# Widening three of the seven block products per gate/up pair: hi and lo token halves streamed together, with the PSUM halves summed afterwards

A Trainium2 kernel in raw Bass, reviewed for correctness before it was run.

## The reference

~~~python
import math
import jax, jax.numpy as jnp
from jax import lax
import numpy as np
D_MODEL = 1024
BATCH = 1
SEQ = 512
DEPTH = 1
HEAD_DIM = 64
N_MOBA_HEADS = 6
N_FOX_HEADS = 6
CONV_CH = 256
MOBA_W = N_MOBA_HEADS * HEAD_DIM
FOX_W = N_FOX_HEADS * HEAD_DIM
MIX_W = MOBA_W + FOX_W + CONV_CH
SPLIT_SIZES = [MOBA_W, MOBA_W, MOBA_W, FOX_W, FOX_W, FOX_W, N_FOX_HEADS, CONV_CH, CONV_CH, CONV_CH]
IN_W = int(sum(SPLIT_SIZES))
SPLIT_IDX = [int(v) for v in np.cumsum(SPLIT_SIZES)[:-1]]
MOBA_BLOCK = 256
MOBA_TOPK = 3
MOBA_Q_CHUNK = 32
FOX_Q_BLOCK = 128
CONV_WIDTH = 3
REL_BUCKETS = 32
REL_MAX_DIST = 128
D_FF = -(-8 * D_MODEL // (3 * 256)) * 256
RMS_EPS = 1e-6
kernel_name = "hybrid_moba_fox_shortconv_block"
def rms_norm(x, g):
    xf = x.astype(jnp.float32)
    y = xf * lax.rsqrt(jnp.mean(xf * xf, axis=-1, keepdims=True) + RMS_EPS)
    return (y * g.astype(jnp.float32)).astype(x.dtype)
def t5_bucket(dist):
    max_exact = REL_BUCKETS // 2
    n = jnp.maximum(dist, 0)
    nf = jnp.maximum(n, 1).astype(jnp.float32)
    large = max_exact + (jnp.log(nf / max_exact) / math.log(REL_MAX_DIST / max_exact)
                         * (REL_BUCKETS - max_exact)).astype(jnp.int32)
    large = jnp.minimum(large, REL_BUCKETS - 1)
    return jnp.where(n < max_exact, n, large)
def moba_attention(q, k, v, rel_bias):
    B, H, S, Dh = q.shape
    nb = -(-S // MOBA_BLOCK)
    pad = nb * MOBA_BLOCK - S
    kp = jnp.pad(k, ((0, 0), (0, 0), (0, pad), (0, 0)))
    vp = jnp.pad(v, ((0, 0), (0, 0), (0, pad), (0, 0)))
    kb = kp.reshape(B, H, nb, MOBA_BLOCK, Dh)
    vb = vp.reshape(B, H, nb, MOBA_BLOCK, Dh)
    kmean = jnp.mean(kb.astype(jnp.float32), axis=3)
    topk = min(MOBA_TOPK, nb)
    scale = Dh ** -0.5
    rb = rel_bias.astype(jnp.float32)
    rb_t = rb.T
    b_idx = jnp.arange(B)[:, None, None, None]
    h_idx = jnp.arange(H)[None, :, None, None]
    offs = jnp.arange(MOBA_BLOCK)
    C = MOBA_Q_CHUNK
    nC = S // C
    q_chunks = q.reshape(B, H, nC, C, Dh).transpose(2, 0, 1, 3, 4)
    def chunk(args):
        qc, c = args
        t = c * C + jnp.arange(C)
        own = (c * C) // MOBA_BLOCK
        gate = jnp.einsum('bhcd,bhnd->bhcn', qc.astype(jnp.float32), kmean)
        gate = jnp.where(jnp.arange(nb) < own, gate, -jnp.inf)
        _, sel = lax.top_k(gate, topk)
        sel_ok = jnp.arange(topk) < own
        kg = kb[b_idx, h_idx, sel]
        vg = vb[b_idx, h_idx, sel]
        kpos = sel[..., None] * MOBA_BLOCK + offs
        lg = jnp.einsum('bhcd,bhcjpd->bhcjp', qc, kg).astype(jnp.float32) * scale
        lg = lg + rb_t[h_idx[..., None], t5_bucket(t[None, None, :, None, None] - kpos)]
        lg = jnp.where(sel_ok[:, None], lg, -jnp.inf)
        ko = lax.dynamic_slice_in_dim(kp, own * MOBA_BLOCK, MOBA_BLOCK, axis=2)
        vo = lax.dynamic_slice_in_dim(vp, own * MOBA_BLOCK, MOBA_BLOCK, axis=2)
        dist = t[:, None] - (own * MOBA_BLOCK + offs)[None, :]
        lo = jnp.einsum('bhcd,bhpd->bhcp', qc, ko).astype(jnp.float32) * scale
        lo = lo + jnp.transpose(rb[t5_bucket(dist)], (2, 0, 1))
        lo = jnp.where(dist >= 0, lo, -jnp.inf)
        logits = jnp.concatenate([lo, lg.reshape(B, H, C, topk * MOBA_BLOCK)], axis=-1)
        p = jax.nn.softmax(logits, axis=-1).astype(v.dtype)
        po = p[..., :MOBA_BLOCK]
        pg = p[..., MOBA_BLOCK:].reshape(B, H, C, topk, MOBA_BLOCK)
        return (jnp.einsum('bhcp,bhpd->bhcd', po, vo)
                + jnp.einsum('bhcjp,bhcjpd->bhcd', pg, vg))
    out = lax.map(chunk, (q_chunks, jnp.arange(nC)))
    return out.transpose(1, 2, 0, 3, 4).reshape(B, H, S, Dh)
def forgetting_attention(q, k, v, log_f):
    B, H, S, Dh = q.shape
    scale = Dh ** -0.5
    cum = lax.cumsum(log_f, axis=2)
    nQ = S // FOX_Q_BLOCK
    qb = q.reshape(B, H, nQ, FOX_Q_BLOCK, Dh).transpose(2, 0, 1, 3, 4)
    cb = cum.reshape(B, H, nQ, FOX_Q_BLOCK).transpose(2, 0, 1, 3)
    kpos = jnp.arange(S)
    def blk(args):
        qi, ci, i = args
        t = i * FOX_Q_BLOCK + jnp.arange(FOX_Q_BLOCK)
        lg = (jnp.einsum('bhqd,bhsd->bhqs', qi, k).astype(jnp.float32) * scale
              + ci[..., None] - cum[:, :, None, :])
        lg = jnp.where(kpos[None, :] <= t[:, None], lg, -jnp.inf)
        p = jax.nn.softmax(lg, axis=-1).astype(v.dtype)
        return jnp.einsum('bhqs,bhsd->bhqd', p, v)
    out = lax.map(blk, (qb, cb, jnp.arange(nQ)))
    return out.transpose(1, 2, 0, 3, 4).reshape(B, H, S, Dh)
def short_conv_mixer(gate_b, gate_c, h, conv_w):
    u = gate_c * h
    y = lax.conv_general_dilated(u, conv_w[:, None, :].astype(u.dtype), window_strides=(1,),
                                 padding=[(CONV_WIDTH - 1, 0)],
                                 dimension_numbers=('NWC', 'WIO', 'NWC'),
                                 feature_group_count=CONV_CH)
    return gate_b * y
def hybrid_layer(x, w_in, b_f, conv_w, w_out, rel_bias, g_pre_mix, g_post_mix,
                 g_pre_ffn, g_post_ffn, w_gate, w_up, w_down):
    B, S, _ = x.shape
    hn = rms_norm(x, g_pre_mix)
    proj = hn @ w_in
    mq, mk, mv, fq, fk, fv, f_logit, cvb, cvc, cvh = jnp.split(proj, SPLIT_IDX, axis=-1)
    def heads(t, n):
        return t.reshape(B, S, n, HEAD_DIM).transpose(0, 2, 1, 3)
    def merge(o):
        return o.transpose(0, 2, 1, 3).reshape(B, S, -1)
    moba = moba_attention(heads(mq, N_MOBA_HEADS), heads(mk, N_MOBA_HEADS),
                          heads(mv, N_MOBA_HEADS), rel_bias)
    log_f = jax.nn.log_sigmoid((f_logit + b_f).astype(jnp.float32)).transpose(0, 2, 1)
    fox = forgetting_attention(heads(fq, N_FOX_HEADS), heads(fk, N_FOX_HEADS),
                               heads(fv, N_FOX_HEADS), log_f)
    conv = short_conv_mixer(cvb, cvc, cvh, conv_w)
    mixed = jnp.concatenate([merge(moba), merge(fox), conv], axis=-1) @ w_out
    x = x + rms_norm(mixed, g_post_mix)
    h2 = rms_norm(x, g_pre_ffn)
    ff = (jax.nn.silu(h2 @ w_gate) * (h2 @ w_up)) @ w_down
    return x + rms_norm(ff, g_post_ffn)
def setup_inputs(seed: int = 0) -> dict:
    key = jax.random.key(seed)
    ks = jax.random.split(key, 14)
    f32 = jnp.float32
    nrm = lambda k, shape, s: (jax.random.normal(k, shape, f32) * s).astype(f32)
    return {
        "x": nrm(ks[0], (BATCH, SEQ, D_MODEL), 1.0),
        "w_in": nrm(ks[1], (DEPTH, D_MODEL, IN_W), D_MODEL ** -0.5),
        "b_f": 2.0 + nrm(ks[2], (DEPTH, N_FOX_HEADS), 0.1),
        "conv_w": nrm(ks[3], (DEPTH, CONV_WIDTH, CONV_CH), CONV_WIDTH ** -0.5),
        "w_out": nrm(ks[4], (DEPTH, MIX_W, D_MODEL), MIX_W ** -0.5),
        "rel_bias": nrm(ks[5], (REL_BUCKETS, N_MOBA_HEADS), 0.5),
        "g_pre_mix": 1.0 + nrm(ks[6], (DEPTH, D_MODEL), 0.05),
        "g_post_mix": 1.0 + nrm(ks[7], (DEPTH, D_MODEL), 0.05),
        "g_pre_ffn": 1.0 + nrm(ks[8], (DEPTH, D_MODEL), 0.05),
        "g_post_ffn": 1.0 + nrm(ks[9], (DEPTH, D_MODEL), 0.05),
        "w_gate": nrm(ks[10], (DEPTH, D_MODEL, D_FF), D_MODEL ** -0.5),
        "w_up": nrm(ks[11], (DEPTH, D_MODEL, D_FF), D_MODEL ** -0.5),
        "w_down": nrm(ks[12], (DEPTH, D_FF, D_MODEL), D_FF ** -0.5),
    }
def reference(x, w_in, b_f, conv_w, w_out, rel_bias, g_pre_mix, g_post_mix,
              g_pre_ffn, g_post_ffn, w_gate, w_up, w_down):
    for l in range(DEPTH):
        x = hybrid_layer(x, w_in[l], b_f[l], conv_w[l], w_out[l], rel_bias,
                         g_pre_mix[l], g_post_mix[l], g_pre_ffn[l], g_post_ffn[l],
                         w_gate[l], w_up[l], w_down[l])
    return x
_drawn_inputs = setup_inputs
def setup_inputs(seed=0):
    import zlib
    import numpy as np
    out = dict(_drawn_inputs(seed))
    spreads = {}
    factors = {'b_f': 18.787}
    for name, (base, spread) in spreads.items():
        noise = np.random.default_rng([zlib.crc32(name.encode()), seed]).standard_normal(out[name].shape)
        drawn = base * np.exp(spread * noise) if base else spread * noise
        out[name] = __import__('jax').numpy.asarray(drawn.astype(out[name].dtype))
    for name, factor in factors.items():
        out[name] = (out[name] * factor).astype(out[name].dtype)
    return out
~~~

## The kernel before

This version passed the check below.

Parts that the change does not touch are left out, as marked.

~~~python
from contextlib import ExitStack
import concourse.bass as bass
from concourse import mybir
ALU = mybir.AluOpType
ACT = mybir.ActivationFunctionType
F32 = mybir.dt.float32
F32R = mybir.dt.float32r
BF16 = mybir.dt.bfloat16
P = 128
SEQ = 512
D = 1024
TT = SEQ // P
KT = D // P
DH = 64
N_MOBA = 6
N_FOX = 6
PAIRS = (N_MOBA + N_FOX) // 2
MOBA_PAIRS = N_MOBA // 2
CONV_CH = 256
D_FF = 2816
FT = D_FF // P
MOBA_W = N_MOBA * DH
FOX_W = N_FOX * DH
EPS = 1e-6
SCALE = DH ** -0.5
MASKED = -1.0e30
BUCKETS = 32
REL = 640
LO_COL = 32
U_WOUT = 24
U_GU = U_WOUT + KT
U_DOWN = U_GU + 2 * FT
WOUT_ORDER = [6, 0, 1, 2, 3, 4, 7, 5]
RAW = 4
DK = FT // 2
DOWN_PRODUCTS = 7
DOWN_GROUPS = ((3, 5), (5, 7), (7, 9), (9, 11), (0, 2), (2, 3))
DG = len(DOWN_GROUPS)
DOWN_SPLITS = DOWN_PRODUCTS * DG
DSLOTS = 4
A_BANK, B_BANK, C_BANK = 0, 2, 4
DOWN_CHAIN = ((A_BANK, True), (B_BANK, True), (C_BANK, True), (A_BANK, False), (C_BANK, False), (A_BANK, False),
              (A_BANK, False))
DOWN_SOURCE = (("x", "in", 1), ("y", "in", 1), ("x", "added", 1), ("x", "added", 2), ("y", "in", 2), ("y", "added", 1),
               ("x", "added", 3))
TAIL_GROUP = 2
DOWN_PARTS = (slice(0, 6), slice(6, DK))
PLAIN = 2
SP_PAIRS = FT - PLAIN
LAST_Q = SP_PAIRS - 1
HALF = SEQ // 2
HK = KT // 2
# ... lines 53 to 57 left out
SBANKS = ((0, 1, 4, 5), (2, 3, 6, 7))
PROJ = (0, 1)
SBANK = (2, 3)
TBANK = (4, 5)
OBANK = 6
VTBANK = 7
XT_BANKS = (2, 3, 4, 5, 6, 7, 2, 3)
WARM = (16, 1, 2, 0)
MIX_BANKS = (2, 0, 2, 0)
GU_BANKS = ((6, 7), (2, 3))
STEPS = 8 * PAIRS
def group(p, j):
    return j if p == 0 else 4 + 3 * (p - 1) + j
F_GROUP = 3
CONV_GROUP = group(PAIRS, 0)
GROUPS = CONV_GROUP + 6
WOUT_SLOT = ("ext0", 0, 1, 2, 3, "ext1", "ext2", "ext3")
# ... lines 75 to 86 left out
def has_hi(G):
    return G != F_GROUP and G < CONV_GROUP and (G if G < 3 else G - 4) % 3 != 2
def finished(g):
    if g < 0:
# ... lines 91 to 104 left out
def hybrid_block(nc, x, w_in_units, w_f, b_f, conv_w, w_out, rel_bias, bucket_onehot, g_pre_mix, g_post_mix,
                 g_pre_ffn, g_post_ffn, w_gate_units, w_up_units, w_down, out):
    rel_rows = nc.dram_tensor("rel_rows", (N_MOBA, REL), F32, kind="Internal")
    cum_rows = nc.dram_tensor("cum_rows", (N_FOX, SEQ), F32, kind="Internal")
    x1_rows = nc.dram_tensor("x1_rows", (SEQ, D), F32, kind="Internal")
    with ExitStack() as ctx:
        def sem(name):
            return ctx.enter_context(nc.semaphore(name))
        base = (nc.sbuf_base + 63) // 64 * 64
        KB = 1024
        def at(name, offset, shape, dt=F32):
            return nc.alloc_sbuf_tensor_at(name, shape, dt, offset=base + offset)
        o = 0
        x_sb = at("x_sb", o, [P, TT, D])
        h2_f = [at(f"h2_f{t}", o + 4 * KB * t, [P, KT, P]) for t in range(TT)]; o += 16 * KB
        hn_hi = at("hn_hi", o, [P, KT, SEQ], F32R)
        hn_lo = at("hn_lo", o + 16 * KB, [P, KT, SEQ], F32R)
        sp_s1, sp_v6, sp_v67, sp_g2 = (at(name, o + (2 * k + 1) * KB, [P, HALF])
                                       for k, name in enumerate(("sp_s1", "sp_v6", "sp_v67", "sp_g2")))
        o += 32 * KB
        cat_hi = at("cat_hi", o, [P, KT, SEQ], F32R)
        cat_lo = at("cat_lo", o + 16 * KB, [P, KT, SEQ], F32R)
        tok_hi = at("tok_hi", o, [P, 4, HK, HALF], F32R)
        tok_f = at("tok_f", o + 16 * KB, [P, 4, HK, HALF])
        tok_lo = at("tok_lo", o + 16 * KB, [P, 4, HK, HALF], F32R)
        o += 32 * KB
        raw = [at(f"raw{n}", o + 4 * KB * n, [P, KT, P]) for n in range(RAW)]; o += 4 * KB * RAW
        w_hi = [at(f"w_hi{n}", o + 8 * KB * n, [P, KT, P], F32R) for n in range(4)]
        w_lo = [at(f"w_lo{n}", o + 8 * KB * n + 4 * KB, [P, KT, P], F32R) for n in range(4)]; o += 32 * KB
        a = o
        v_hl = [at("v_hl0", a, [P, TT, 2, P], F32R), at("v_hl1", a + 56 * KB, [P, TT, 2, P], F32R)]
        o_sum = at("o_sum", a + 60 * KB, [P, SEQ])
        vT = at("vT", a + 6 * KB, [P, SEQ])
        logits = at("logits", a + 8 * KB, [P, 2, SEQ])
        probs = [at("probs0", a + 12 * KB, [P, SEQ]), at("probs1", a + 14 * KB, [P, SEQ])]
        pT_hi = at("pT_hi", a + 16 * KB, [P, TT, SEQ], F32R)
        pT_lo = at("pT_lo", a + 24 * KB, [P, TT, SEQ], F32R)
        xn = at("xn", a + 16 * KB, [P, TT, D])
        squares = at("squares", a, [P, D])
# ... lines 144 to 162 left out
        act = at("act", a, [P, FT, SEQ])
        silu_g = at("silu_g", a + 59 * KB, [P, 2, SEQ])
        form_hi = [at("form_hi0", 96 * KB, [P, 7, HK, P], F32R), at("form_hi1", 0, [P, 7, HK, P], F32R)]
        form_lo = [at("form_lo0", a + 44 * KB, [P, 7, HK, P], F32R), at("form_lo1", 112 * KB, [P, 7, HK, P], F32R)]
# ... lines 167 to 211 left out
        bank = ctx.enter_context(nc.psum_tensor("bank", [P, 8, SEQ], F32))
# ... lines 213 to 276 left out
        up_done = sem("up_done")
        silu_done = sem("silu_done")
        act_done = sem("act_done")
        down_in = {"x": [sem(f"down_x_in{g}") for g in range(DG)], "y": [sem(f"down_y_in{g}") for g in range(DG)]}
# ... lines 281 to 294 left out
        half_eps_done = sem("half_eps_done")
        half_scaled = sem("half_scaled")
        y_done = sem("y_done")
        x1_out = [sem(f"x1_out{t}") for t in range(TT)]
        x1_back = sem("x1_back")
        h2_f_done = sem("h2_f_done")
        tok_sum = sem("tok_sum")
        tok_hi_done = sem("tok_hi_done")
        tok_lo_done = sem("tok_lo_done")
        form_sum = sem("form_sum")
        form_rest_sum = sem("form_rest_sum")
        form_hi_done = sem("form_hi_done")
        form_lo_done = sem("form_lo_done")
        prod = sem("prod")
        s1_done = sem("s1_done")
        post = sem("post")
        SQ1, SQ2, SQ3, SQ4 = range(4)
        def norm_no(n, t):
            return {SQ1: t + 1, SQ2: TT + 2 * t + 1, SQ3: TT + 2 * t + 2, SQ4: 3 * TT + t + 1}[n]
        def down_block(f_half, n_half, g):
            k0, k1 = DOWN_GROUPS[g]
            return w_down[P * (DK * f_half + k0):P * (DK * f_half + k1),
                          SEQ * n_half:SEQ * (n_half + 1)].rearrange("(k p) n -> p k n", p=P)
        def down_raw(s):
            n, g = divmod(s, DG)
            which, by, count = DOWN_SOURCE[n]
            k0, k1 = DOWN_GROUPS[g]
            return ((down_x, down_y)[which == "y"][:, k0:k1, :], (down_in if by == "in" else down_added)[which][g],
                    16 * count)
        def down_form(n):
            first, second = slice(0, HALF), slice(HALF, SEQ)
            if n == 0:
                return act[:, 0:DK, first]
            if n == 1:
                return act[:, DK:FT, first]
            if n == 6:
                return act[:, DK:FT, second]
            return down_s[:, :, :]
        def raw_count(q):
            return 16 * ((U_GU + 2 * PLAIN + 2 * q) // RAW + 1)
        def halves_of(u):
            return raw[u][:, :, :].rearrange("p (h k) n -> p h k n", h=2)
        def split_slot(u):
            if U_WOUT <= u < U_GU:
                slot = WOUT_SLOT[u - U_WOUT]
                if isinstance(slot, int):
                    return w_hi[slot], w_lo[slot]
                return ext_hi[int(slot[3])], ext_lo[int(slot[3])]
            if U_GU <= u < U_GU + 2:
                return fst_hi[u - U_GU], fst_lo[u - U_GU]
# ... lines 345 to 347 left out
        def _(sp):
# ... lines 349 to 377 left out
            def load_down(which, f_half, n_half, g):
                k0, k1 = DOWN_GROUPS[g]
                dst = (down_x, down_y)[which == "y"]
                sp.dma_start(dst[:, k0:k1, :], down_block(f_half, n_half, g)).then_inc(down_in[which][g], 16)
            for g in range(DG):
                if g % 2 == 0 and g < 4:
                    sp.wait_ge(form_lo_done, 4 * (SP_PAIRS - 1 + g // 2))
                if g == 4:
                    sp.wait_ge(prod, 7 * SP_PAIRS)
                load_down("x", 0, 0, g)
            for g in range(DG):
# ... lines 389 to 406 left out
        def _(pool):
# ... lines 408 to 488 left out
            def weight_sums(par, read):
# ... lines 490 to 493 left out
                a21, a22 = up[:, 0:HK, :], up[:, HK:KT, :]
                nc.gpsimd.tensor_tensor(sum_f[:, 0, :, :], a21, a22, ALU.add).then_inc(form_sum, 1)
                nc.gpsimd.tensor_tensor(sum_f[:, 2, :, :], a11, a21, ALU.subtract).then_inc(form_sum, 1)
            pool.wait_ge(mix_done, TT)
# ... lines 498 to 525 left out
        def _(act_e):
            def split(u, value=None):
                hi, _ = split_slot(u)
                v = u if value is None else value
                act_e.wait_ge(raw_in[u % RAW], 16 * (v // RAW + 1) if value is None else value)
                nc.scalar.copy(hi[:, :, :], raw[u % RAW][:, :, :]).then_inc(hi_done, 1)
            def sum_squares(n, t, src, junk):
                nc.scalar.activation(junk, src, ACT.Square, accum_out=sumsq[:, n, t:t + 1]).then_inc(sq_done, 1)
# ... lines 534 to 551 left out
            act_e.wait_ge(consts_done, 4)
            nc.scalar.copy(wf_hl[:, :, 0:N_FOX], wf_raw[:, :, :]).then_inc(wf_hi_done, 1)
            split(3)
            def evac_hi(G):
# ... lines 556 to 582 left out
            def evac_o_top(head):
                act_e.wait_ge(pv_done, head + 1)
                if head >= 1:
                    act_e.wait_ge(o_summed, head)
                nc.scalar.copy(o_top[:, :], bank[DH:P, OBANK, :]).then_inc(o_top_done, 1)
            def evac_o(p):
                act_e.wait_ge(o_summed, 2 * p + 2)
                nc.scalar.copy(cat_hi[:, p, :], o_sum[:, :]).then_inc(o_hi, 1)
            def forget_log():
                act_e.wait_ge(f_z_done, 2)
# ... lines 593 to 600 left out
            for g in range(STEPS + 2):
# ... lines 602 to 632 left out
                if g - 8 * (PAIRS - 1) in conv_hi_at:
                    c = conv_hi_at[g - 8 * (PAIRS - 1)]
                    act_e.wait_ge(proj_read, CONV_GROUP + 3 * c + 3)
                    nc.scalar.copy(cat_hi[:, 6 + c, :], conv_o[:, :]).then_inc(conv_hi, 1)
            split(U_WOUT + 6)
            act_e.wait_ge(conv_step, 8)
# ... lines 639 to 645 left out
            def evac_h2(t):
                for b in range(2):
                    act_e.wait_ge(h2T_done, 2 * t + b + 1)
                    src = bank[:, TBANK[b], :].rearrange("p (k q) -> p k q", q=P)
                    nc.scalar.copy(hn_hi[:, 4 * b:4 * b + 4, P * t:P * (t + 1)], src).then_inc(h2_hi, 1)
                    if b == 0:
                        act_e.wait_ge(x1_out[t], 16)
                    nc.scalar.copy(h2_f[t][:, 4 * b:4 * b + 4, :], src).then_inc(h2_f_done, 1)
            for t in range(TT):
                if t == TT - 1:
# ... lines 656 to 666 left out
            def silu(f, par):
                act_e.wait_ge(gate_done, f + 1)
                nc.scalar.activation(silu_g[:, par, :], bank[:, GU_BANKS[par][0], :], ACT.Silu).then_inc(silu_done, 1)
            def down_hi(s):
                src, sem_in, count = down_raw(s)
                act_e.wait_ge(sem_in, count)
                if s >= DSLOTS:
                    act_e.wait_ge(dw_used, s - DSLOTS + 1)
                k0, k1 = DOWN_GROUPS[s % DG]
                nc.scalar.copy(dw_hi[s % DSLOTS][:, 0:k1 - k0, :], src).then_inc(dw_hi_done, 1)
            def down_form_hi(n):
                if n == 1:
# ... lines 679 to 681 left out
                if n >= 2:
                    act_e.wait_ge(dw_used, DG * (n - 1))
                nc.scalar.copy(da_hi[n % 2][:, :, :], down_form(n)).then_inc(da_hi_done, 1)
            def keep(n, dst):
                b = DOWN_CHAIN[n][0]
                act_e.wait_ge(dw_used, DG * (n + 1))
                nc.scalar.copy(dst[:, :, :], bank[:, b:b + 2, :]).then_inc(kept, 1)
            def gate_hi(par, read, used):
                if used is not None:
                    act_e.wait_ge(prod, used)
                act_e.wait_ge(raw_in[2 * par], read)
                nc.scalar.copy(form_hi[par][:, A11:A12 + 1, :, :], halves_of(2 * par)).then_inc(form_hi_done, 1)
            def sum_hi(par, first, count):
                if first == S3:
                    act_e.wait_ge(form_sum, count)
                act_e.wait_ge(form_rest_sum, count - (first == S1))
                nc.scalar.copy(form_hi[par][:, first:first + 2, :, :], sum_f[:, first - S1:first - S1 + 2, :, :]
                               ).then_inc(form_hi_done, 1)
            def up_hi(par, read):
                act_e.wait_ge(raw_in[2 * par + 1], read)
                nc.scalar.copy(form_hi[par][:, A22, :, :], raw[2 * par + 1][:, HK:KT, :]).then_inc(form_hi_done, 1)
            def silu_second(q, par):
                act_e.wait_ge(post, q * 5 + (C12 + 1))
                nc.scalar.activation(silu_g[:, par, HALF:SEQ], sp_g2[:, :], ACT.Silu).then_inc(silu_done, 1)
            def keep_p1(q, par):
                act_e.wait_ge(prod, q * 7 + (P1 + 1))
                if not isinstance(q, int) or q >= 1:
                    act_e.wait_ge(post, q * 5 + (V6 + 1 - 5))
                nc.scalar.copy(sp_s1[:, :], bank[:, SBANKS[par][0], 0:HALF]).then_inc(s1_done, 1)
            def silu_first(q, par):
                act_e.wait_ge(prod, q * 7 + (P2 + 1))
                act_e.wait_ge(act_done, q + 1)
                nc.scalar.activation(silu_g[:, par, 0:HALF], bank[:, SBANKS[par][0], 0:HALF], ACT.Silu
                                     ).then_inc(silu_done, 1)
            def forms(q, par, head=True, tail=True):
                read = raw_count(q) if isinstance(q, int) else q * 8 + (raw_count(par) - 8 * par)
                if head:
                    gate_hi(par, read, None if isinstance(q, int) and q < 2 else (q - 1) * 7)
                if tail:
                    sum_hi(par, S1, q * 2 + 2)
                    sum_hi(par, S3, q * 2 + 2)
                    up_hi(par, read)
            forms(0, 0)
            act_e.wait_ge(tok_sum, 8)
            for n in (T2, T3, T1, T4):
                nc.scalar.copy(tok_hi[:, n, :, :], tok_f[:, n, :, :]).then_inc(tok_hi_done, 1)
            for f in range(PLAIN):
                silu(f, f)
            def turn(q, par):
                more = not isinstance(q, int) or q < LAST_Q
                if more:
                    if isinstance(q, int) and q == 0:
                        act_e.wait_ge(h2_lo, 2 * TT)
                        act_e.wait_ge(up_done, PLAIN)
                    forms(q + 1, 1 - par, tail=False)
                else:
                    act_e.wait_ge(prod, 7 * LAST_Q)
                if not isinstance(q, int) or q >= 1:
                    silu_second(q - 1, 1 - par)
                keep_p1(q, par)
                if more:
                    forms(q + 1, 1 - par, head=False)
                else:
                    down_form_hi(0)
                    act_e.wait_ge(form_lo_done, 4 * SP_PAIRS)
                    down_hi(0)
                    down_hi(1)
# ... lines 749 to 756 left out
            silu_second(LAST_Q, LAST_Q % 2)
            act_e.wait_ge(prod, 7 * SP_PAIRS)
            keep_at = {DG + 4: (0, c11), 3 * DG + 4: (2, c22), 4 * DG + 4: (3, c12)}
            for s in range(2, 4 * DG):
# ... lines 761 to 799 left out
        def _(dve):
# ... lines 801 to 831 left out
            def conv_tail(G):
# ... lines 833 to 839 left out
                elif m == 1:
# ... lines 841 to 847 left out
                    for n, tap in enumerate((1, 0)):
                        dve.wait_ge(conv_step, 4 * c + 2 + n)
                        nc.vector.scalar_tensor_tensor(out=conv_y[:, :], in0=conv_u[:, tap:tap + SEQ],
                                                       scalar=conv_w_c[:, c, tap:tap + 1], in1=conv_y[:, :],
                                                       op0=ALU.mult, op1=ALU.add).then_inc(conv_step, 1)
                else:
                    dve.wait_ge(conv_step, 4 * c + 4)
# ... lines 855 to 909 left out
            def sum_o(head):
# ... lines 911 to 914 left out
                nc.vector.tensor_tensor(o_sum[DH * h:DH * (h + 1), :], bank[0:DH, OBANK, :], o_top[:, :],
                                        ALU.add).then_inc(o_summed, 1)
            def evac_o(p):
                dve.wait_ge(o_hi, p + 1)
# ... lines 919 to 1004 left out
            for t in range(TT):
# ... lines 1006 to 1023 left out
                dve.wait_ge(mix_normed, t + 1)
                nc.vector.tensor_tensor(x_sb[:, t, :], x_sb[:, t, :], y, ALU.add).then_inc(x1_done, 1)
                if t == TT - 1:
                    token_sum(2)
# ... lines 1028 to 1035 left out
            def gated(f):
                dve.wait_ge(silu_done, f + 1)
                dve.wait_ge(up_done, f + 1)
                nc.vector.tensor_tensor(act[:, f, :], bank[:, GU_BANKS[f][1], :], silu_g[:, f, :], ALU.mult
                                        ).then_inc(act_done, 1)
            def form_rest(q, par, part):
                dve.wait_ge(form_hi_done, q * 4 + (part + 1))
                if part == H1:
                    src, sl = halves_of(2 * par), slice(A11, A12 + 1)
                elif part == H2:
                    src, sl = halves_of(2 * par + 1)[:, 1:2, :, :], slice(A22, A22 + 1)
                else:
                    first = S1 if part == H3A else S3
                    src, sl = sum_f[:, first - S1:first - S1 + 2, :, :], slice(first, first + 2)
                nc.vector.tensor_tensor(form_lo[par][:, sl, :, :], src, form_hi[par][:, sl, :, :], ALU.subtract
                                        ).then_inc(form_lo_done, 1)
            def second_sum(q, par):
                dve.wait_ge(form_sum, q * 2 + 1)
                nc.vector.tensor_tensor(sum_f[:, 1, :, :], sum_f[:, 0, :, :], raw[2 * par][:, 0:HK, :], ALU.subtract
                                        ).then_inc(form_rest_sum, 1)
            def fourth_sum(q, par):
                dve.wait_ge(raw_in[2 * par], raw_count(q) if isinstance(q, int) else
                            q * 8 + (raw_count(par) - 8 * par))
                dve.wait_ge(form_rest_sum, q * 2 + 1)
                nc.vector.tensor_tensor(sum_f[:, 3, :, :], raw[2 * par][:, HK:KT, :], sum_f[:, 1, :, :], ALU.subtract
                                        ).then_inc(form_rest_sum, 1)
            def gate_second(q, par):
                dve.wait_ge(prod, q * 7 + (P3 + 1))
                dve.wait_ge(post, q * 5 + (V6 + 1))
                if not isinstance(q, int) or q >= 1:
                    dve.wait_ge(silu_done, q * 2 + PLAIN)
                nc.vector.tensor_tensor(sp_g2[:, :], bank[:, SBANKS[par][3], 0:HALF], sp_v6[:, :], ALU.add
                                        ).then_inc(post, 1)
            def product_of(q, par):
                dve.wait_ge(post, q * 5 + (C21 + 1))
                dve.wait_ge(silu_done, q * 2 + (PLAIN + 2))
                dst = act[:, q + PLAIN, :] if isinstance(q, int) else \
                    act[:, bass.ds(q + PLAIN, 1), :].rearrange("p o n -> p (o n)")
                nc.vector.tensor_tensor(dst, up_sb[:, par, :], silu_g[:, par, :], ALU.mult).then_inc(act_done, 1)
            def sum_v6(q, par):
                dve.wait_ge(s1_done, q + 1)
                dve.wait_ge(prod, q * 7 + (P6 + 1))
                nc.vector.tensor_tensor(sp_v6[:, :], bank[:, SBANKS[par][1], 0:HALF], sp_s1[:, :], ALU.add
                                        ).then_inc(post, 1)
            def sum_v67(q, par):
                dve.wait_ge(prod, q * 7 + (P7 + 1))
                dve.wait_ge(post, q * 5 + (V6 + 1))
                nc.vector.tensor_tensor(sp_v67[:, :], bank[:, SBANKS[par][2], 0:HALF], sp_v6[:, :], ALU.add
                                        ).then_inc(post, 1)
            def up_second(q, par):
                dve.wait_ge(prod, q * 7 + (P5 + 1))
                dve.wait_ge(post, q * 5 + (V67 + 1))
                nc.vector.tensor_tensor(up_sb[:, par, HALF:SEQ], bank[:, SBANKS[par][3], 0:HALF], sp_v67[:, :],
                                        ALU.add).then_inc(post, 1)
            def up_first(q, par):
                dve.wait_ge(prod, q * 7 + (P4 + 1))
                nc.vector.tensor_tensor(up_sb[:, par, 0:HALF], bank[:, SBANKS[par][2], 0:HALF], sp_v6[:, :],
                                        ALU.add).then_inc(post, 1)
            def down_lo(s):
                k0, k1 = DOWN_GROUPS[s % DG]
                src, _, _ = down_raw(s)
                dve.wait_ge(dw_hi_done, s + 1)
                nc.vector.tensor_tensor(dw_lo[s % DSLOTS][:, 0:k1 - k0, :], src, dw_hi[s % DSLOTS][:, 0:k1 - k0, :],
                                        ALU.subtract).then_inc(dw_lo_done, 1)
            def down_form_lo(n, part):
# ... lines 1101 to 1104 left out
            def down_sums(n, part):
                k = DOWN_PARTS[part]
                a11, a12 = act[:, 0:DK, 0:HALF], act[:, DK:FT, 0:HALF]
                a21, a22 = act[:, 0:DK, HALF:SEQ], act[:, DK:FT, HALF:SEQ]
                if n >= 3:
                    dve.wait_ge(down_sum, 2 * (n - 2))
# ... lines 1111 to 1113 left out
                in0, in1, op = {2: (a21, a22, ALU.subtract), 3: (down_s[:, :, :], a11, ALU.subtract),
                                4: (down_s[:, :, :], a12, ALU.add), 5: (a11, a21, ALU.subtract)}[n]
                nc.vector.tensor_tensor(down_s[:, k, :], in0[:, k, :], in1[:, k, :], op).then_inc(down_sum, 1)
            def join(n, dst, from_bank_first, op, kept_no):
# ... lines 1118 to 1128 left out
            for part in (H3A, H3B, H2):
                form_rest(0, 0, part)
            for m, n in enumerate((T2, T3, T1, T4)):
                dve.wait_ge(tok_hi_done, m + 1)
                nc.vector.tensor_tensor(tok_lo[:, n, :, :], tok_f[:, n, :, :], tok_hi[:, n, :, :], ALU.subtract
                                        ).then_inc(tok_lo_done, 1)
            for f in range(PLAIN):
                gated(f)
            def turn(q, par):
                more = not isinstance(q, int) or q < LAST_Q
                before = not isinstance(q, int) or q >= 1
                if before:
                    gate_second(q - 1, 1 - par)
                if more:
                    second_sum(q + 1, 1 - par)
                    form_rest(q + 1, 1 - par, H1)
                    fourth_sum(q + 1, 1 - par)
                if before:
                    product_of(q - 1, 1 - par)
                sum_v6(q, par)
                if more:
                    form_rest(q + 1, 1 - par, H3A)
                else:
                    down_form_lo(0, 0)
                sum_v67(q, par)
                if more:
                    form_rest(q + 1, 1 - par, H3B)
                else:
                    down_form_lo(0, 1)
                up_second(q, par)
                if more:
                    form_rest(q + 1, 1 - par, H2)
                else:
                    down_lo(0)
                up_first(q, par)
                if not more:
                    down_lo(1)
            for q in range(2):
                turn(q, q)
            with dve.Fori(1, SP_PAIRS // 2 - 1) as i:
                for par in range(2):
                    turn(i * 2 + par, par)
            for q in (LAST_Q - 1, LAST_Q):
                turn(q, q % 2)
            gate_second(LAST_Q, LAST_Q % 2)
            product_of(LAST_Q, LAST_Q % 2)
            for s in range(2, 6 * DG + 2):
                n, g = divmod(s, DG)
                down_lo(s)
                if g in (1, 2) and 2 <= n + 1 <= 5:
                    down_sums(n + 1, g - 1)
                if g in (4, 5) and s < 6 * DG:
                    down_form_lo(n + 1, g - 4)
                if g == 4:
                    if n == 2:
                        join(1, c11, True, ALU.add, 1)
                    if n == 5:
                        join(4, c12, True, ALU.subtract, 3)
            for t in range(2):
                if t == 0:
# ... lines 1189 to 1212 left out
            for t in range(2):
# ... lines 1214 to 1218 left out
                for h, c in ((1, c22), (0, c21)):
                    nc.vector.scalar_tensor_tensor(out=c[:, t, :], in0=c[:, t, :], scalar=rstd[:, SQ4, 2 + t:3 + t],
                                                   in1=x1_sb[:, 2 + t, SEQ * h:SEQ * (h + 1)], op0=ALU.mult,
                                                   op1=ALU.add).then_inc(y_done, 1)
        @block.tensor
        def _(pe):
            def product(out_ap, st, mv, first, last):
                (sh, sl), (mh, ml) = st, mv
                nc.tensor.matmul(out_ap, sh, mh, start=first, stop=False)
# ... lines 1228 to 1233 left out
            def relative_rows():
# ... lines 1235 to 1237 left out
                nc.tensor.matmul(bank[0:N_MOBA, PROJ[1], 0:REL - SEQ], relb[:, :], onehot[:, SEQ:REL], start=True,
                                 stop=True).then_inc(rel_done, 1)
            for t in range(TT):
                warm(t, WARM[t])
# ... lines 1242 to 1249 left out
            def proj_step(G, u, k):
# ... lines 1251 to 1257 left out
                if k == KT - 1:
                    mm.then_inc(proj_done, 1)
            def pass_of(j, ks, weight, part, first=False, last=False):
                for k in ks:
                    mm = nc.tensor.matmul(bank[:, PROJ[j], :], weight[j][:, k, :], part[:, k, :],
# ... lines 1263 to 1295 left out
            pe.wait_ge(lo_done, 2)
            pass_of(1, range(KT), w_lo, hn_hi, last=True).then_inc(proj_done, 1)
            for k in range(KT):
                proj_step(group(0, 2), 2, k)
# ... lines 1300 to 1403 left out
            for t in range(1, TT):
# ... lines 1405 to 1408 left out
                for n in range(KT):
                    mix_part(t, n)
                    if n == (5 if t == TT - 1 else 6):
                        h2_tokens(t - 1)
            def ff_half(slot, b, tokens):
                for k in range(KT):
                    mm = product(bank[:, b, tokens], (slot[0][:, k, :], slot[1][:, k, :]),
                                 (hn_hi[:, k, tokens], hn_lo[:, k, tokens]), k == 0, k == KT - 1)
                return mm
            pe.wait_ge(lo_done, U_GU + 2)
# ... lines 1419 to 1430 left out
            pe.wait_ge(h2_lo, 2 * TT)
            ff_half(g0, GU_BANKS[0][0], late).then_inc(gate_done, 1)
            ff_half(u0, GU_BANKS[0][1], late).then_inc(up_done, 1)
            ff_half(g1, GU_BANKS[1][0], late).then_inc(gate_done, 1)
            pe.wait_ge(lo_done, U_GU + 4)
            ff_half(u1, GU_BANKS[1][1], every).then_inc(up_done, 1)
            def block_product(bank_no, par, form, mv, first):
                for k in range(HK):
                    st = form_hi[par][:, form, k, :], form_lo[par][:, form, k, :]
                    (sh, sl), (mh, ml) = st, mv(k)
                    out_ap = bank[:, bank_no, 0:HALF]
                    nc.tensor.matmul(out_ap, sh, mh, start=first and k == 0, stop=False, skip_group_check=True)
                    nc.tensor.matmul(out_ap, sh, ml, start=False, stop=False, skip_group_check=True)
                    mm = nc.tensor.matmul(out_ap, sl, mh, start=False, stop=k == HK - 1, skip_group_check=True)
                mm.then_inc(prod, 1)
            def direct(k0, c0):
                return lambda k: (hn_hi[:, k0 + k, c0:c0 + HALF], hn_lo[:, k0 + k, c0:c0 + HALF])
            def tokens(n):
                return lambda k: (tok_hi[:, n, k, :], tok_lo[:, n, k, :])
            def pair(q, par):
                first_pair = isinstance(q, int) and q == 0
                a_bank, b_bank, c_bank, d_bank = (SBANKS[par][n] for n in (0, 1, 3, 2))
                pe.wait_ge(form_lo_done, q * 4 + (H1 + 1))
                if not first_pair:
                    pe.wait_ge(silu_done, q * 2 + (PLAIN - 3))
                    if isinstance(q, int) and q == 1:
                        pe.wait_ge(act_done, PLAIN)
                    else:
                        pe.wait_ge(post, q * 5 - 5)
                block_product(a_bank, par, A11, direct(0, 0), True)
                pe.wait_ge(form_lo_done, q * 4 + (H3B + 1))
                if first_pair:
                    pe.wait_ge(tok_lo_done, 1)
                block_product(b_bank, par, S2, tokens(T2), True)
                if first_pair:
                    pe.wait_ge(tok_lo_done, 2)
                block_product(d_bank, par, S3, tokens(T3), True)
                if first_pair:
                    pe.wait_ge(tok_lo_done, 3)
                block_product(c_bank, par, S1, tokens(T1), True)
                pe.wait_ge(s1_done, q + 1)
                block_product(a_bank, par, A12, direct(HK, 0), False)
                pe.wait_ge(form_lo_done, q * 4 + (H2 + 1))
                if first_pair:
                    pe.wait_ge(tok_lo_done, 4)
                pe.wait_ge(post, q * 5 + (V67 + 1))
                block_product(d_bank, par, A22, tokens(T4), False)
                pe.wait_ge(post, q * 5 + (C22 + 1))
                block_product(c_bank, par, S4, direct(HK, HALF), False)
            for q in range(2):
                pair(q, q)
            with pe.Fori(1, SP_PAIRS // 2) as i:
                for par in range(2):
                    pair(i * 2 + par, par)
            def down_mm(n, k, slot, j, t, first, last):
                b = DOWN_CHAIN[n][0]
                (sh, sl), (mh, ml) = (da_hi[n % 2], da_lo[n % 2]), (dw_hi[slot], dw_lo[slot])
                tokens_of = slice(P * t, P * (t + 1))
                out_ap = bank[:, b + t, :]
                nc.tensor.matmul(out_ap, sh[:, k, tokens_of], mh[:, j, :], start=first and DOWN_CHAIN[n][1],
                                 stop=False, skip_group_check=True)
                nc.tensor.matmul(out_ap, sh[:, k, tokens_of], ml[:, j, :], start=False, stop=False,
                                 skip_group_check=True)
                return nc.tensor.matmul(out_ap, sl[:, k, tokens_of], mh[:, j, :], start=False, stop=last,
                                        skip_group_check=True)
            def down_group(n, g, ts):
                s = DG * n + g
                k0, k1 = DOWN_GROUPS[g]
                for k in range(k0, k1):
                    for t in ts:
                        mm = down_mm(n, k, s % DSLOTS, k - k0, t, g == 0 and k == k0, g == DG - 1 and k == k1 - 1)
                return mm
            pe.wait_ge(silu_done, 2 * LAST_Q + PLAIN - 1)
            pe.wait_ge(post, 5 * LAST_Q)
            for n in range(DOWN_PRODUCTS - 1):
                pe.wait_ge(da_lo_done, 2 * (n + 1))
                if n == 1:
                    pe.wait_ge(silu_done, 2 * LAST_Q + PLAIN + 1)
                    pe.wait_ge(post, 5 * SP_PAIRS)
                if 3 <= n <= 5:
                    pe.wait_ge(kept, n - 2)
                for g in range(DG if n < 5 else DG - 2):
                    pe.wait_ge(dw_lo_done, DG * n + g + 1)
                    down_group(n, g, range(2)).then_inc(dw_used, 1)
            pe.wait_ge(dw_lo_done, DG * 6)
            for g in (DG - 2, DG - 1):
                mm = down_group(5, g, (0,))
            mm.then_inc(u3_done, 1)
            for g in (DG - 2, DG - 1):
                down_group(5, g, (1,)).then_inc(dw_used, 1)
            pe.wait_ge(da_lo_done, 2 * DOWN_PRODUCTS)
            pe.wait_ge(dw_lo_done, DG * 6 + 2)
            for t in range(2):
# ... lines 1524 to 1544 left out
def kernel(x, w_in, b_f, conv_w, w_out, rel_bias, g_pre_mix, g_post_mix, g_pre_ffn, g_post_ffn, w_gate, w_up,
# ... lines 1546 to 1579 left out
    for name, a in arrays.items():
        a = np.ascontiguousarray(a)
        ins[f"in_{name}"] = a
        args.append(nc.dram_tensor(f"in_{name}", a.shape, mybir.dt.from_np(a.dtype), kind="ExternalInput").ap())
    out = nc.dram_tensor("out", (SEQ, D), F32, kind="ExternalOutput").ap()
# ... lines 1585 to 1588 left out
~~~

## The change

In the seven-product gate/up stage, the products A11, S2 and A12 now stream the hi and lo token parts as one 512-column moving operand. The views `hn_hl` and `tok_hl` span the adjacent hi and lo buffers, so one matmul with the hi weights replaces two. The hi·lo terms land in the second half of the bank, and ScalarE and VectorE add the two halves to form P1, V6 and C11. New semaphores order those sums, and the tensor engine's bank-reuse waits move from `silu_done` and `s1_done` to `c11_done` and `p1_done`.

~~~diff
--- before.py
+++ after.py
@@ -118,14 +118,17 @@
         x_sb = at("x_sb", o, [P, TT, D])
         h2_f = [at(f"h2_f{t}", o + 4 * KB * t, [P, KT, P]) for t in range(TT)]; o += 16 * KB
         hn_hi = at("hn_hi", o, [P, KT, SEQ], F32R)
         hn_lo = at("hn_lo", o + 16 * KB, [P, KT, SEQ], F32R)
+        hn_hl = at("hn_hl", o, [P, 2, KT, SEQ], F32R)
+        sp_c11 = at("sp_c11", o + 17 * KB, [P, HALF])
         sp_s1, sp_v6, sp_v67, sp_g2 = (at(name, o + (2 * k + 1) * KB, [P, HALF])
                                        for k, name in enumerate(("sp_s1", "sp_v6", "sp_v67", "sp_g2")))
         o += 32 * KB
         cat_hi = at("cat_hi", o, [P, KT, SEQ], F32R)
         cat_lo = at("cat_lo", o + 16 * KB, [P, KT, SEQ], F32R)
         tok_hi = at("tok_hi", o, [P, 4, HK, HALF], F32R)
+        tok_hl = at("tok_hl", o, [P, 2, 4, HK, HALF], F32R)
         tok_f = at("tok_f", o + 16 * KB, [P, 4, HK, HALF])
         tok_lo = at("tok_lo", o + 16 * KB, [P, 4, HK, HALF], F32R)
         o += 32 * KB
         raw = [at(f"raw{n}", o + 4 * KB * n, [P, KT, P]) for n in range(RAW)]; o += 4 * KB * RAW
@@ -306,8 +309,12 @@
         form_hi_done = sem("form_hi_done")
         form_lo_done = sem("form_lo_done")
         prod = sem("prod")
         s1_done = sem("s1_done")
+        p1_done = sem("p1_done")
+        c11_kept = sem("c11_kept")
+        c11_done = sem("c11_done")
+        v6_half = sem("v6_half")
         post = sem("post")
         SQ1, SQ2, SQ3, SQ4 = range(4)
         def norm_no(n, t):
             return {SQ1: t + 1, SQ2: TT + 2 * t + 1, SQ3: TT + 2 * t + 2, SQ4: 3 * TT + t + 1}[n]
@@ -706,14 +713,17 @@
             def keep_p1(q, par):
                 act_e.wait_ge(prod, q * 7 + (P1 + 1))
                 if not isinstance(q, int) or q >= 1:
                     act_e.wait_ge(post, q * 5 + (V6 + 1 - 5))
-                nc.scalar.copy(sp_s1[:, :], bank[:, SBANKS[par][0], 0:HALF]).then_inc(s1_done, 1)
+                nc.scalar.copy(sp_s1[:, :], bank[:, SBANKS[par][0], HALF:SEQ]).then_inc(s1_done, 1)
             def silu_first(q, par):
                 act_e.wait_ge(prod, q * 7 + (P2 + 1))
+                if not isinstance(q, int) or q >= 1:
+                    act_e.wait_ge(silu_done, q * 2 + (PLAIN - 1))
+                nc.scalar.copy(sp_c11[:, :], bank[:, SBANKS[par][0], HALF:SEQ]).then_inc(c11_kept, 1)
+                act_e.wait_ge(c11_done, q + 1)
                 act_e.wait_ge(act_done, q + 1)
-                nc.scalar.activation(silu_g[:, par, 0:HALF], bank[:, SBANKS[par][0], 0:HALF], ACT.Silu
-                                     ).then_inc(silu_done, 1)
+                nc.scalar.activation(silu_g[:, par, 0:HALF], sp_c11[:, :], ACT.Silu).then_inc(silu_done, 1)
             def forms(q, par, head=True, tail=True):
                 read = raw_count(q) if isinstance(q, int) else q * 8 + (raw_count(par) - 8 * par)
                 if head:
                     gate_hi(par, read, None if isinstance(q, int) and q < 2 else (q - 1) * 7)
@@ -1071,13 +1081,23 @@
                 dve.wait_ge(silu_done, q * 2 + (PLAIN + 2))
                 dst = act[:, q + PLAIN, :] if isinstance(q, int) else \
                     act[:, bass.ds(q + PLAIN, 1), :].rearrange("p o n -> p (o n)")
                 nc.vector.tensor_tensor(dst, up_sb[:, par, :], silu_g[:, par, :], ALU.mult).then_inc(act_done, 1)
+            def sum_p1(q, par):
+                dve.wait_ge(s1_done, q + 1)
+                nc.vector.tensor_tensor(sp_s1[:, :], bank[:, SBANKS[par][0], 0:HALF], sp_s1[:, :], ALU.add
+                                        ).then_inc(p1_done, 1)
+            def sum_c11(q, par):
+                dve.wait_ge(c11_kept, q + 1)
+                nc.vector.tensor_tensor(sp_c11[:, :], bank[:, SBANKS[par][0], 0:HALF], sp_c11[:, :], ALU.add
+                                        ).then_inc(c11_done, 1)
             def sum_v6(q, par):
-                dve.wait_ge(s1_done, q + 1)
+                dve.wait_ge(p1_done, q + 1)
                 dve.wait_ge(prod, q * 7 + (P6 + 1))
-                nc.vector.tensor_tensor(sp_v6[:, :], bank[:, SBANKS[par][1], 0:HALF], sp_s1[:, :], ALU.add
-                                        ).then_inc(post, 1)
+                wide = bank[:, SBANKS[par][1], :]
+                nc.vector.tensor_tensor(sp_s1[:, :], wide[:, 0:HALF], sp_s1[:, :], ALU.add).then_inc(v6_half, 1)
+                dve.wait_ge(v6_half, q + 1)
+                nc.vector.tensor_tensor(sp_v6[:, :], wide[:, HALF:SEQ], sp_s1[:, :], ALU.add).then_inc(post, 1)
             def sum_v67(q, par):
                 dve.wait_ge(prod, q * 7 + (P7 + 1))
                 dve.wait_ge(post, q * 5 + (V6 + 1))
                 nc.vector.tensor_tensor(sp_v67[:, :], bank[:, SBANKS[par][2], 0:HALF], sp_v6[:, :], ALU.add
@@ -1144,8 +1164,9 @@
                     form_rest(q + 1, 1 - par, H1)
                     fourth_sum(q + 1, 1 - par)
                 if before:
                     product_of(q - 1, 1 - par)
+                sum_p1(q, par)
                 sum_v6(q, par)
                 if more:
                     form_rest(q + 1, 1 - par, H3A)
                 else:
@@ -1159,8 +1180,9 @@
                 if more:
                     form_rest(q + 1, 1 - par, H2)
                 else:
                     down_lo(0)
+                sum_c11(q, par)
                 up_first(q, par)
                 if not more:
                     down_lo(1)
             for q in range(2):
@@ -1442,35 +1464,49 @@
                     nc.tensor.matmul(out_ap, sh, mh, start=first and k == 0, stop=False, skip_group_check=True)
                     nc.tensor.matmul(out_ap, sh, ml, start=False, stop=False, skip_group_check=True)
                     mm = nc.tensor.matmul(out_ap, sl, mh, start=False, stop=k == HK - 1, skip_group_check=True)
                 mm.then_inc(prod, 1)
+            def wide_product(bank_no, par, form, mv, first):
+                for k in range(HK):
+                    mh, m_hl = mv(k)
+                    nc.tensor.matmul(bank[:, bank_no, :].rearrange("p (two n) -> p two n", two=2),
+                                     form_hi[par][:, form, k, :], m_hl, start=first and k == 0, stop=False,
+                                     skip_group_check=True)
+                    mm = nc.tensor.matmul(bank[:, bank_no, 0:HALF], form_lo[par][:, form, k, :], mh, start=False,
+                                          stop=k == HK - 1, skip_group_check=True)
+                mm.then_inc(prod, 1)
             def direct(k0, c0):
                 return lambda k: (hn_hi[:, k0 + k, c0:c0 + HALF], hn_lo[:, k0 + k, c0:c0 + HALF])
+            def direct_wide(k0, c0):
+                return lambda k: (hn_hi[:, k0 + k, c0:c0 + HALF], hn_hl[:, :, k0 + k, c0:c0 + HALF])
             def tokens(n):
                 return lambda k: (tok_hi[:, n, k, :], tok_lo[:, n, k, :])
+            def tokens_wide(n):
+                return lambda k: (tok_hi[:, n, k, :], tok_hl[:, :, n, k, :])
             def pair(q, par):
                 first_pair = isinstance(q, int) and q == 0
                 a_bank, b_bank, c_bank, d_bank = (SBANKS[par][n] for n in (0, 1, 3, 2))
                 pe.wait_ge(form_lo_done, q * 4 + (H1 + 1))
                 if not first_pair:
-                    pe.wait_ge(silu_done, q * 2 + (PLAIN - 3))
+                    if not isinstance(q, int):
+                        pe.wait_ge(c11_done, q - 1)
                     if isinstance(q, int) and q == 1:
                         pe.wait_ge(act_done, PLAIN)
                     else:
                         pe.wait_ge(post, q * 5 - 5)
-                block_product(a_bank, par, A11, direct(0, 0), True)
+                wide_product(a_bank, par, A11, direct_wide(0, 0), True)
                 pe.wait_ge(form_lo_done, q * 4 + (H3B + 1))
                 if first_pair:
                     pe.wait_ge(tok_lo_done, 1)
-                block_product(b_bank, par, S2, tokens(T2), True)
+                wide_product(b_bank, par, S2, tokens_wide(T2), True)
                 if first_pair:
                     pe.wait_ge(tok_lo_done, 2)
                 block_product(d_bank, par, S3, tokens(T3), True)
                 if first_pair:
                     pe.wait_ge(tok_lo_done, 3)
                 block_product(c_bank, par, S1, tokens(T1), True)
-                pe.wait_ge(s1_done, q + 1)
-                block_product(a_bank, par, A12, direct(HK, 0), False)
+                pe.wait_ge(p1_done, q + 1)
+                wide_product(a_bank, par, A12, direct_wide(HK, 0), False)
                 pe.wait_ge(form_lo_done, q * 4 + (H2 + 1))
                 if first_pair:
                     pe.wait_ge(tok_lo_done, 4)
                 pe.wait_ge(post, q * 5 + (V67 + 1))
@@ -1499,14 +1535,14 @@
                 for k in range(k0, k1):
                     for t in ts:
                         mm = down_mm(n, k, s % DSLOTS, k - k0, t, g == 0 and k == k0, g == DG - 1 and k == k1 - 1)
                 return mm
-            pe.wait_ge(silu_done, 2 * LAST_Q + PLAIN - 1)
+            pe.wait_ge(c11_done, LAST_Q)
             pe.wait_ge(post, 5 * LAST_Q)
             for n in range(DOWN_PRODUCTS - 1):
                 pe.wait_ge(da_lo_done, 2 * (n + 1))
                 if n == 1:
-                    pe.wait_ge(silu_done, 2 * LAST_Q + PLAIN + 1)
+                    pe.wait_ge(c11_done, SP_PAIRS)
                     pe.wait_ge(post, 5 * SP_PAIRS)
                 if 3 <= n <= 5:
                     pe.wait_ge(kept, n - 2)
                 for g in range(DG if n < 5 else DG - 2):
~~~

## The check

The check is the build for the chip, then a run in the instruction-level simulator with its race detector on. The run must end, and the outputs must be finite and agree with the reference within bounds. The ways it can end:

A. it passes
B. a data race: two accesses to the same memory (SBUF, PSUM or DRAM) that nothing orders, a PSUM bank conflict among them
C. a semaphore race: a wait that different increments can meet, or an increment or clear that is not ordered with a wait and can change what the wait sees
D. deadlock or hang: instructions wait on each other for ever, whether the build finds the cycle, the simulator stops, or the run times out
E. NaN or inf turns up in an output or on the way
F. wrong values: finite, but they differ from the reference by more than the check allows
G. a read of memory that was never written or still holds another tile's data, or an access out of bounds
H. the build refuses the kernel: no space, an operand or instruction that the hardware rules do not allow, or a check of the builder such as low-precision accumulation
I. the chip stops the program with an error

## The review, before the run

**Views.** `hn_hi` and `hn_lo` are 16 KB each and adjacent, so `hn_hl[:, 1]` is exactly `hn_lo`. The same holds for `tok_hl`. Moving operand and output are both `[128, 2, 256]`, which is 512 fp32 columns and one bank.

**Accumulation.** The first hi matmul has `start=first and k == 0` and writes all 512 columns, so the bits of both halves are set. The lo-weight matmul then accumulates on `0:HALF`. A12 accumulates on both halves with `first=False`. The second half never sees `stop=True`, but `skip_group_check=True` is set and stop does not change the data.

**Arithmetic.** `keep_p1` copies half 1 and `sum_p1` adds half 0, giving P1. `sum_v6` adds both halves of P6. C11 is half 0 plus half 1 of bank a after P2. All three are correct.

**Bank a.**
- ACT reads after `prod` P1. DVE reads after `s1_done`. PE starts A12 after `p1_done, q + 1`, so neither reader overlaps the write.
- After P2, ACT copies, then DVE reads after `c11_kept`.
- Reuse at q+2 needs sum_c11(q). `c11_done, q - 1` covers it, and `post, q*5 - 5` already implies it.
- At q=1, `act_done, PLAIN` implies both plain silu reads, because `gated` waits on `silu_done`.

**Bank b.** Both reads precede the V6 increment, and `post` covers reuse.

**Down phase.** Banks 0 and 1 need q=18: `c11_done, 19` and `post, 95`. Banks 2 and 3 need q=19: `c11_done, 20` and `post, 100`. Both sets are right.

**sp_s1.** It is now updated in place by DVE. The next `keep_p1` waits for V6 of the previous pair. The in-place read-after-write is guarded by `p1_done` and `v6_half`.

**sp_c11.** silu_done is 2q+3 after silu_first(q), so the wait `q*2 + (PLAIN - 1)` = 2q+1 is exactly silu_first(q-1). DVE writes after `c11_kept`, and ACT reads after `c11_done`.

**Counts.** VectorE runs q = 0, 1, then 2..17 in the loop, then 18 and 19. Each new semaphore therefore reaches 20, one increment per trip, from one engine.

**Deadlock.**
- silu_first(q) now waits on DVE's sum_c11(q), behind `form_rest(q+1, H2)`. ACT issues up_hi(q+1) in the tail forms, ahead of silu_first if that call closes the ACT turn, which the silu counts support.
- P2(q) now waits on sum_p1(q), which follows product_of(q-1) and form_rest(q+1, H1). These need products of q-1 and ACT work ahead of keep_p1(q).
- In the last turn `down_lo(0)` needs `down_hi(0)`, also issued ahead of silu_first. No cycle appears.

**Early overlap of sp_c11.** It lies in `hn_lo[:, 0, 256:512]`. The pairs read only columns 0:256 for k 0..3. The plain pairs are finished, since ACT waited on `up_done, PLAIN` and `h2_lo`. The wide operand steps over the scratch holes in `hn_hi`, so an exact detector sees no overlap. A bounding-range one would complain.

**Least trusted place: late reuse of sp_c11's bytes.**
- Before the change this hole in hn_lo was dead once `prod` reached 140. Now silu_first(19) reads it after c11_done 20, and nothing orders that with `prod` 140.
- A DMA into it (down_y or x1_sb) gated only by `sp.wait_ge(prod, 7 * SP_PAIRS)` would race. Those placements are not shown.
- The 22 KB down_y fits in the tok area just below down_x, which would be safe.
- DVE writes after product_of(19) are ordered. `dw_used` ≥ 3 is also late enough.

**Build.** There are four more semaphores and no new instruction kinds. One PSUM input per VectorE instruction is kept. `hn_hl` and `tok_hl` are written only through their aliases.

Chances: A 70, B 16, C 2, D 3, E 1, F 3, G 2, H 3, I 0.
Forecast: A

## The result

The version read memory that it had not written, or went out of bounds.

~~~text
RuntimeError: Attempt to read data for sbuf tensor hn_hl_56 (id: 13) accessed memory that's potentially conflicting with
  - hn_hi_54 (line 116, 
~~~

## The repair

A later version passed the same check. Against the failing version:

~~~diff
--- before.py
+++ after.py
@@ -111,31 +111,29 @@
         def sem(name):
             return ctx.enter_context(nc.semaphore(name))
         base = (nc.sbuf_base + 63) // 64 * 64
         KB = 1024
         def at(name, offset, shape, dt=F32):
             return nc.alloc_sbuf_tensor_at(name, shape, dt, offset=base + offset)
         o = 0
         x_sb = at("x_sb", o, [P, TT, D])
         h2_f = [at(f"h2_f{t}", o + 4 * KB * t, [P, KT, P]) for t in range(TT)]; o += 16 * KB
-        hn_hi = at("hn_hi", o, [P, KT, SEQ], F32R)
-        hn_lo = at("hn_lo", o + 16 * KB, [P, KT, SEQ], F32R)
         hn_hl = at("hn_hl", o, [P, 2, KT, SEQ], F32R)
+        hn_hi, hn_lo = hn_hl[:, 0, :, :], hn_hl[:, 1, :, :]
         sp_c11 = at("sp_c11", o + 17 * KB, [P, HALF])
         sp_s1, sp_v6, sp_v67, sp_g2 = (at(name, o + (2 * k + 1) * KB, [P, HALF])
                                        for k, name in enumerate(("sp_s1", "sp_v6", "sp_v67", "sp_g2")))
         o += 32 * KB
         cat_hi = at("cat_hi", o, [P, KT, SEQ], F32R)
         cat_lo = at("cat_lo", o + 16 * KB, [P, KT, SEQ], F32R)
-        tok_hi = at("tok_hi", o, [P, 4, HK, HALF], F32R)
         tok_hl = at("tok_hl", o, [P, 2, 4, HK, HALF], F32R)
+        tok_hi, tok_lo = tok_hl[:, 0, :, :, :], tok_hl[:, 1, :, :, :]
         tok_f = at("tok_f", o + 16 * KB, [P, 4, HK, HALF])
-        tok_lo = at("tok_lo", o + 16 * KB, [P, 4, HK, HALF], F32R)
         o += 32 * KB
         raw = [at(f"raw{n}", o + 4 * KB * n, [P, KT, P]) for n in range(RAW)]; o += 4 * KB * RAW
         w_hi = [at(f"w_hi{n}", o + 8 * KB * n, [P, KT, P], F32R) for n in range(4)]
         w_lo = [at(f"w_lo{n}", o + 8 * KB * n + 4 * KB, [P, KT, P], F32R) for n in range(4)]; o += 32 * KB
         a = o
         v_hl = [at("v_hl0", a, [P, TT, 2, P], F32R), at("v_hl1", a + 56 * KB, [P, TT, 2, P], F32R)]
         o_sum = at("o_sum", a + 60 * KB, [P, SEQ])
         vT = at("vT", a + 6 * KB, [P, SEQ])
         logits = at("logits", a + 8 * KB, [P, 2, SEQ])
~~~

## Which parts matter

Each of these was run through the same check:

- only the part of the repair at lines 120 to 123 (from `hn_hi = at("hn_hi", o, [P, KT, SEQ], F32R)`) of the failing version: read memory that it had not written, or went out of bounds ("RuntimeError: Attempt to read data for sbuf tensor tok_hl_63 (id: 20) accessed memory that's potentially conflicting with /   - tok_hi_62 (line 116, ")
- only the part of the repair at lines 129 to 132 (from `tok_hi = at("tok_hi", o, [P, 4, HK, HALF], F32R)`) of the failing version: read memory that it had not written, or went out of bounds, as before

## Why

**The fault.** Two of the tensors that the change allocates are read while their bytes belong to other tensors:

`hn_hl = at("hn_hl", o, [P, 2, KT, SEQ], F32R)`
`tok_hl = at("tok_hl", o, [P, 2, 4, HK, HALF], F32R)`

Each `at(...)` is its own `nc.alloc_sbuf_tensor_at` call. `hn_hl` is therefore a third tensor beside `hn_hi` and `hn_lo`, not a view of them. `tok_hl` stands in the same way beside `tok_hi` and `tok_lo`.

Both names are new, so the diff lists every use of them. `hn_hl` is used only in `direct_wide` and `tok_hl` only in `tokens_wide`, each time as a matmul operand that is read. No instruction writes either one. All the data arrive under other names, such as `nc.scalar.copy(hn_hi[:, 4 * b:4 * b + 4, P * t:P * (t + 1)], src)` and `nc.scalar.copy(tok_hi[:, n, :, :], tok_f[:, n, :, :])`.

**How the message comes about.** The simulator records which tensor the bytes belong to and refuses a plain matmul's read of bytes that still belong to another one.

The first read of `hn_hl` in the tensor engine's order is `wide_product(a_bank, par, A11, direct_wide(0, 0), True)` in `pair(0, 0)`. Its moving operand starts in the 16 KB that `hn_hi` wrote. The tool names exactly that pair: a read for `hn_hl_56`, conflicting with `hn_hi_54`. "line 116" is the allocating `return` inside `at`, counted from line 111 of the repair's first hunk.

**The repair.** It allocates only `hn_hl` and takes the halves as slices:

`hn_hi, hn_lo = hn_hl[:, 0, :, :], hn_hl[:, 1, :, :]`

It does the same with `tok_hi, tok_lo = tok_hl[:, 0, :, :, :], tok_hl[:, 1, :, :, :]`. In each region every write of the hi and lo parts and every wide read now goes through one tensor.

The runs of parts show that both halves are needed.
- With the `hn` part alone, the failure moves on to `tok_hl_63` against `tok_hi_62`. This fits `wide_product(b_bank, par, S2, tokens_wide(T2), True)`, the only reader of `tok_hl`.
- With the `tok` part alone, it fails as before.

In each part, removing the separate allocations and adding the slices form one step. Nothing in the repair is idle.

**Cure or silence.** No address, instruction, wait or semaphore changes: `hn_hl[:, 0]` starts at the old `hn_hi` offset and `hn_hl[:, 1]` 16 KB later. The repair corrects what the checker is told about ownership. The bytes read are the same.

**What was not at fault.** The scratch tensors `sp_c11`, `sp_s1`, `sp_v6`, `sp_v67` and `sp_g2` stay separate allocations inside the `hn` region, and the repaired version passes. So does `tok_f`, which still overlaps `tok_lo`: it is a separate allocation written and read under its own name. The new PSUM sums and semaphores are also unchanged in the passing version.

**Not settled.** The message is cut after its first entry, so further conflicting tensors may have been listed. It names no instruction, so the failing trip is inferred from code order.

## On a chip

Probably only the checker objects. The Trainium skill's page "SBUF — State Buffer" describes an operand as a start address with step and count pairs, with no tensor name in it, and by the code's offsets the wide operand addresses the very bytes that the `hn_hi`, `hn_lo`, `tok_hi` and `tok_lo` writes filled. The failing version was not run on a chip.

## The review in hindsight

The review had the cause in hand and passed over it. Under Build it says "`hn_hl` and `tok_hl` are written only through their aliases.", lists that among the safe points, and gives G a chance of 2.

The **Views** step was right that "`hn_hl[:, 1]` is exactly `hn_lo`" by address, and stopped there. The review did not ask whether the simulator would let one tensor read bytes that belong to another.

The printed lines were enough to see it. `hn_hi`, `hn_lo` and `hn_hl` come from three separate `at(...)` calls, and neither `hn_hl` nor `tok_hl` is ever a destination. The simulator's rule against reading another tile's bytes then applies to the first wide matmul.

The distrust went to the late reuse of `sp_c11`'s bytes. The repaired version keeps that placement and its waits, and it passes. The remark that the wide operand "steps over the scratch holes" also held up: those scratch tensors stay separate and raise no objection. The checks of PSUM halves, semaphore counts and deadlock agree with the passing version, which keeps all of them.

## What to carry to other kernels

When a change adds a wider or reshaped name over existing SBUF bytes, check whether it is a slice of the same allocation or a new allocation at the same offset. If it is a new allocation, look for a write through that very name before the first read; the simulator can refuse a read of bytes that still belong to another tensor even when addresses and ordering are right. Allocate the widest tensor once and derive the parts from it, and do so for every region treated this way, since repairing one of the two regions here left the other failing.
